# A change to a kernel

A Trainium2 kernel in raw Bass. Each change is traced through the code before it is run; then its result is given, and at the end why.

## The inputs

From the reference program:

~~~python
D_MODEL = 1024
BATCH = 1
SEQ = 1024
DEPTH = 1
CHUNK = 64
HEAD_DIM = 64
PLE_DIM = 256
EPS = 1e-6
A_HEADS = 8
A_KV_HEADS = 2
A_GROUP = A_HEADS // A_KV_HEADS
A_WINDOW = 128
A_BAND_CHUNKS = A_WINDOW // CHUNK
A_WIDTH = A_HEADS * HEAD_DIM
A_QKV = (A_HEADS + 2 * A_KV_HEADS) * HEAD_DIM
B_HEADS = 16
B_HEAD_DIM = 64
B_WIDTH = B_HEADS * B_HEAD_DIM
B_GROUPS = 2
B_STATE = 128
B_CONV = 4
B_XBC = B_WIDTH + 2 * B_GROUPS * B_STATE
B_IN = B_WIDTH + B_XBC + B_HEADS
C_HEADS = 8
C_WIDTH = C_HEADS * HEAD_DIM
C_LEFT_CHUNKS = 8
C_BAND_CHUNKS = C_LEFT_CHUNKS + 1
C_REL_FUTURE = CHUNK - 1
C_REL_PAST = 256
C_REL_SIZE = C_REL_FUTURE + C_REL_PAST + 1
C_QKV = 3 * C_WIDTH
MIX_WIDTH = A_WIDTH + B_WIDTH + C_WIDTH
IN_WIDTH = A_QKV + B_IN + C_QKV
PEER_HEADS = 8
PEER_KEYS = 128
PEER_EXPERTS = PEER_KEYS * PEER_KEYS
PEER_KEY_DIM = 256
PEER_TOPK = 16
PEER_TOKEN_BLOCK = 128
kernel_name = "hybrid_stream_swa_ssd_chunkrel_peer"
~~~

The reference program's inputs, by name, type and shape:

~~~text
x: float32 [1, 1024, 1024]
p: float32 [1, 1, 1024, 256]
mix_norm: float32 [1, 1024]
w_in: float32 [1, 1024, 4880]
a_q_norm: float32 [1, 64]
a_k_norm: float32 [1, 64]
a_sinks: float32 [1, 8]
a_out_norm: float32 [1, 512]
b_conv_w: float32 [1, 4, 1536]
b_conv_b: float32 [1, 1536]
b_dt_bias: float32 [1, 16]
b_a_log: float32 [1, 16]
b_d: float32 [1, 16]
b_out_norm: float32 [1, 1024]
c_q_norm: float32 [1, 64]
c_k_norm: float32 [1, 64]
c_rel_bias: float32 [1, 8, 320]
c_out_norm: float32 [1, 512]
w_out: float32 [1, 2048, 1024]
ffn_norm: float32 [1, 1024]
peer_w_query: float32 [1, 1024, 2048]
peer_sub_keys: float32 [1, 8, 2, 128, 128]
peer_u: float32 [1, 16384, 1024]
peer_v: float32 [1, 16384, 1024]
ple_norm: float32 [1, 1024]
ple_w_gate: float32 [1, 1024, 1024]
ple_w_proj: float32 [1, 256, 1024]
~~~

## The kernel

This version passes the check below. Parts that the changes do not touch are left out, as marked.

~~~python
from contextlib import ExitStack
import numpy as np
import concourse.bass as bass
from concourse import mybir
F32 = mybir.dt.float32
U32 = mybir.dt.uint32
ALU = mybir.AluOpType
ACT = mybir.ActivationFunctionType
AX = mybir.AxisListType
P = 128
SEQ, D = 1024, 1024
TILES = SEQ // P
DCH = D // P
CHUNK, HD = 64, 64
# ... lines 15 to 19 left out
B_WIDTH, B_HEADS, B_GROUPS, B_CONV = 1024, 16, 2, 4
B_HALF = B_WIDTH // B_GROUPS
# ... lines 22 to 30 left out
PH, PK, PKD, TOPK = 8, 128, 256, 16
KK = PH * TOPK
GT = 2
GROUPS = TILES // GT
NG = GT * P
RW, UNIT, WCH = 3, 512, 4
RU, RV, Q = 8, 8, 4
# ... lines 38 to 43 left out
PART = 2 * TOPK
SEG_PARTS = 4
# ... lines 46 to 63 left out
    at = [((i + 0.5) / len(steps), n, i) for n, steps in enumerate(lists) for i in range(len(steps))]
# ... lines 65 to 75 left out
    for n, (_, t) in enumerate(c_items(g, half)):
# ... lines 77 to 150 left out
    turned = [[("y_t", "b", t, half) for half in range(2)] for t in tiles_of(g)]
    mixed = [("y_t", which, t, 0) for which in "ac" for t in tiles_of(g)]
# ... lines 153 to 166 left out
PACE = dict(n1=9.0, n1_t=1.2, p=7.5, p_sum=2.0, root=4.0, a_k=0.7, a_turn=1.2, c_turn=1.2, a_s=4.2, a_t=1.0, a_v=0.7, a_o=4.0, c_s=3.0,
            c_u=1.0, c_v=0.8, c_o=3.5, x=1.5, x_conv=5.4, dt=1.8, dt_soft=2.5, cs=0.4, z=7.5, y_n=8.0, b_seg=1.4, b_turn=5.0, b_cb=1.6,
            b_off=14.7, b_diag=3.0, b_state=2.6, z_gate=4.5, y_t=1.4, b_n=10.0, o=7.5, n2=14.0, n2_t=1.2, q_t=1.2, q_s=1.2)
# ... lines 170 to 218 left out
    for g, (begin, end) in zip(range(1, GROUPS), FRONT_SPANS):
        steps = front_steps(g) + query_steps(g, range(QUERY_UNITS))
        cost = np.cumsum([PACE.get(st[0], 0.2) for st in steps])
        n, first, last = begin, slot_time(begin), slot_time(end)
# ... lines 223 to 248 left out
class Bank:
    def __init__(self, place, before, waits, begin, done):
        self.place, self.n, self.waits, self.begin, self.done = place, before, waits, begin, done
class BankPlan:
    def __init__(self):
        self.filled, self.copied, self.banks, self.used = {}, {}, {}, {}
        self.last, self.held, self.turn = {}, {}, 0
    def take(self, key, pool, width, copies, counted=True, hold=False):
# ... lines 257 to 261 left out
        begin = self.copied.get(name, 0)
        self.banks[key] = Bank(name, self.filled.get(name, 0), waits, begin, begin + copies)
        self.filled[name] = self.filled.get(name, 0) + counted
        self.copied[name] = begin + copies
# ... lines 266 to 305 left out
        elif kind in ("a_s", "c_s"):
# ... lines 307 to 319 left out
        elif kind in ("g_mm", "g_ple") and at[1] == 0:
            plan.take((kind, at[0]), pool, 2, 1, hold=(kind == "g_ple" and at[0] == LAST))
        elif kind in singles:
# ... lines 323 to 331 left out
class Trunk:
    def __init__(self, nc, ctx, io):
# ... lines 334 to 337 left out
        self.bank = plan.banks
# ... lines 339 to 343 left out
        self.ps = ctx.enter_context(nc.psum_tensor("ps", [P, 8, 512], F32))
# ... lines 345 to 354 left out
        self.mix_gain, self.out_gain, self.ple_gain, self.qk_gain, self.sink, rows, taps, self.conv_bias, wdt = self.const_parts()
        self.rows = rows.rearrange("p (j h) -> p j h", h=B_HEADS)
        self.taps = taps.rearrange("p (c j) -> p c j", j=B_CONV)
        self.wdt = wdt.rearrange("p (c n) -> p c n", n=B_HEADS)
# ... lines 359 to 373 left out
        self.from_start = sb("from_start", [P, HB])
# ... lines 375 to 403 left out
        self.xend = cut(7168, 1024)
# ... lines 405 to 416 left out
        self.y_b = arena(2048, 2048).rearrange("p (t n) -> p t n", n=B_WIDTH)
# ... lines 418 to 466 left out
        self.after = dram("after", (SEQ, D))
        self.cs_rows = dram("cs_rows", (GT * B_HEADS, P))
# ... lines 469 to 483 left out
        self.filled = {p: sem(f"filled_{p}") for p in used}
        self.copied = {p: sem(f"copied_{p}") for p in used}
# ... lines 486 to 515 left out
        at, parts = 0, []
# ... lines 517 to 551 left out
def sync_program(nc, sp, k, io):
    x = io["x"][0]
    rows = lambda ap, t: ap[t * P:(t + 1) * P, :]
    pitch = C_NEAR + P
    every = k.c_bias_all.rearrange("q (h m) -> q h m", h=C_HEADS)
    def filled(key):
        b = k.bank[key]
        sp.wait_ge(k.filled[b.place], b.n + 1)
    def copied(key):
        b = k.bank[key]
        sp.wait_ge(k.copied[b.place], b.done)
# ... lines 563 to 572 left out
    def load_x(t):
        sp.dma_start(k.x_in[:, t % 2, :], rows(x, t)).then_inc(k.x_here[t % 2], 16)
    def load_c_bias(g, i):
        sp.dma_start(k.c_bias[:, i % 2, C_FAR:], k.c_bias_all[:, i * C_NEAR:(i + 1) * C_NEAR]).then_inc(k.bias_in[i % 2], 16)
    def begin():
# ... lines 578 to 598 left out
    def before_out(g):
        copied(("y_t", "b", g * GT + GT - 1, 1))
        for lt in range(GT):
            sp.dma_start(k.h_of(g * GT + lt), rows(x, g * GT + lt)).then_inc(k.h_in[lt], 16)
# ... lines 603 to 605 left out
    def keep_tiles(g):
        for t in filter(through_hbm, tiles_of(g)):
            sp.wait_ge(k.un_full, t + 1)
            sp.dma_start(rows(k.stream, t), k.h_of(t)).then_inc(k.h_out, 16)
# ... lines 610 to 614 left out
    def seg_rows(t):
        sp.wait_ge(k.cs_out, 16)
        src = k.cs_rows[t * B_HEADS:(t + 1) * B_HEADS, :].rearrange("h l -> (h l)").partition_broadcast(P)
        sp.dma_start(k.seg_early[t].rearrange("p b n -> p (b n)"), src).then_inc(k.seg1_in if t else k.seg0_in, 16)
    def stream_in(t):
# ... lines 620 to 624 left out
        sp.dma_start(k.tile_io[:, t % 2, :], rows(k.stream, t)).then_inc(k.tile_here, 16)
# ... lines 626 to 630 left out
    def gate_tile(t):
        if t:
            filled(("g_p", t - 1))
        sp.dma_start(k.p_tok, rows(io["p"][0, 0], t)).then_inc(k.p_in, 16)
        if t < LAST - KEPT:
# ... lines 636 to 638 left out
            sp.dma_start(k.hg[:, t % 2, :], rows(k.after, t)).then_inc(k.hg_in[t % 2], 16)
    def store(t):
        if t < LAST:
            sp.wait_ge(k.g_done, t + 1)
            sp.dma_start(rows(k.out, t), k.sum_of(t)).then_inc(k.stored, 16)
            return
        for half in range(2):
            sp.wait_ge(k.g_done, t + 1 + half)
            sp.dma_start(rows(k.out, t)[:, half_of(half)], k.hg[:, t % 2, half_of(half)]).then_inc(k.stored, 16)
    begin()
    for step in whole_program(LATER["SP"]):
# ... lines 650 to 673 left out
        elif kind == "y_t" and at[0] == "b" and at[1] % GT == GT - 1 and at[2]:
# ... lines 675 to 679 left out
        elif kind == "add" and at[0] < LAST - KEPT:
            sp.wait_ge(k.sum_full, at[0] + 1)
            sp.dma_start(rows(k.after, at[0]), k.tile_io[:, at[0] % 2, :]).then_inc(k.after_out, 16)
# ... lines 683 to 692 left out
def gpsimd_program(nc, pool, k, io):
# ... lines 694 to 716 left out
    def gather_u(n):
# ... lines 718 to 726 left out
        row, here, _ = k.u_slot(n)
        nc.gpsimd.indirect_dma_start(row, None, io["peer_u"][0],
                                     bass.IndirectOffsetOnAxis(ap=k.idx_u[:, t % 2, j:j + 1], axis=0)).then_inc(here, 16)
    def gather_v(n):
        m, r = divmod(n, PART)
        column = r % Q * (PART // Q) + r // Q
        if r == 0:
            b = k.bank["rows", m]
# ... lines 735 to 739 left out
        row, here, _ = k.v_slot(n)
# ... lines 741 to 748 left out
def scalar_program(nc, act, k):
    chain = Chain(act, k.act_link)
    act_fn = nc.scalar.activation
    def filled(key):
        b = k.bank[key]
        act.wait_ge(k.filled[b.place], b.n + 1)
        return b, k.place[b.place], k.copied[b.place]
    def copied(key):
        b = k.bank[key]
        act.wait_ge(k.copied[b.place], b.done)
    def root(mean, width):
        return act_fn(mean, mean, ACT.Sqrt, bias=k.eps[:, 0:1], scale=1.0 / width)
    def n1(g):
# ... lines 762 to 764 left out
        if g == 0:
            chain.link(act_fn(k.ms[:, 0:1], k.eps[:], ACT.Sqrt, bias=k.eps[:, 0:1], scale=1.0))
# ... lines 767 to 771 left out
        for lt in range(GT):
            act.wait_ge(k.n1_rs, GT * g + lt + 1)
            act_fn(k.xn[:, lt, :], k.x_in[:, lt, :], ACT.Copy, scale=k.ms[:, lt:lt + 1]).then_inc(k.xn_full, 1)
    def a_bias(g):
# ... lines 776 to 781 left out
        for i in range(A_HEADS):
            slope = float(np.float32(2.0 ** (-8.0 * (i + 1) / A_HEADS)))
            act_fn(k.a_bias[:, i, :], k.dist[:], ACT.Copy, scale=slope).then_inc(k.a_bias_full, 1)
# ... lines 785 to 789 left out
    def project(g, unit, half):
        if half == 0:
            return
        for lt, t in enumerate(tiles_of(g)):
            _, ps, copied_ = filled(("p", g, unit, lt))
            if unit == "akv":
                squares(g, unit, lt, ps[:, 0:P], P, copied_)
                act_fn(k.kn_a[:, lt, :], ps[:, 0:P], ACT.Copy).then_inc(copied_, 1)
                act_fn(k.v_a[:, t % 3, :], ps[:, P:2 * P], ACT.Copy).then_inc(copied_, 1)
            elif unit == "aq":
                squares(g, unit, lt, ps, UNIT, copied_)
                act_fn(k.qn_a[:, lt].rearrange("p a s d -> p s a d"), ps.rearrange("p (s a d) -> p s a d", s=2, d=HD),
                       ACT.Copy).then_inc(copied_, 1)
            elif unit == "cv":
                act_fn(k.v_c[:, t % 6, :], ps, ACT.Copy).then_inc(copied_, 1)
            elif unit in ("ck", "cq"):
                squares(g, unit, lt, ps, UNIT, copied_)
                act_fn(k.cn[:, "kq".index(unit[1]), lt, :], ps, ACT.Copy).then_inc(copied_, 1)
            else:
                act_fn(k.q[:, lt, :], ps, ACT.Copy).then_inc(copied_, 1)
    def head_roots(g, kind):
        last = k.sq_no[g, "aq" if kind == "a" else kind, GT - 1]
        act.wait_ge(k.sq_sum, last + 1)
        at, n = dict(a=(0, 20), ck=(20, 16), cq=(36, 16))[kind]
        root(k.hm[:, at:at + n], HD).then_inc(k.rooted, 1)
    def gains():
        act.wait_ge(k.qk_ready, 2)
    def a_k(g):
        if g == 0:
            gains()
        _, ps, copied_ = filled(("a_k", g))
        for lt, t in enumerate(tiles_of(g)):
            act_fn(k.kT_a[:, t % 3, :], ps[:, lt * P:(lt + 1) * P], ACT.Copy, scale=k.qk_gain[:, 1:2]).then_inc(copied_, 1)
    def a_turn(t):
        _, ps, copied_ = filled(("a_turn", t))
        lt = t % GT
        act_fn(k.qT_a[:, :, lt * P:(lt + 1) * P], ps.rearrange("p (a n) -> p a n", n=P), ACT.Copy, scale=k.qk_gain[:, 0:1]).then_inc(copied_, 1)
    def c_turn(t, kind):
        _, ps, copied_ = filled(("c_turn", t, kind))
        lt = t % GT
        dst, gain = ((k.kT_c[:, :, t % 6, :], k.qk_gain[:, 3:4]) if kind == "ck" else
                     (k.qT_c[:, :, lt * P:(lt + 1) * P], k.qk_gain[:, 2:3]))
        act_fn(dst, ps.rearrange("p (a n) -> p a n", n=P), ACT.Copy, scale=gain).then_inc(copied_, 1)
    def a_s(t, p):
# ... lines 834 to 836 left out
        for side in range(2):
            i = p + 4 * side
            part = k.a_logits[:, o % 2, side, 0:n]
            act_fn(part, part, ACT.Exp, bias=k.a_neg[:, lt, i:i + 1], scale=-1.0, accum_out=k.a_sum[:, lt, i:i + 1]).then_inc(k.a_p_full, 1)
    def copy_turned(key, no, n):
        _, ps, copied_ = filled(key)
        act_fn((k.pT_a if key[0] == "a_t" else k.pT_c)[:, no % 2, 0:n, :], ps[:, 0:n * P].rearrange("p (k n) -> p k n", n=P), ACT.Copy).then_inc(copied_, 1)
    def a_o(t):
        act.wait_ge(k.se_full, t + 1)
        part = k.a_sink[:, t % GT, :]
        act_fn(part, part, ACT.Exp, scale=-1.0).then_inc(k.se_exp, 1)
    def c_s(g, half, n):
# ... lines 849 to 852 left out
        act_fn(part, part, ACT.Exp, bias=k.c_neg[:, lt, i:i + 1], scale=-1.0, accum_out=k.c_sum[:, lt, i:i + 1]).then_inc(k.c_p_full, 1)
    def x_copy(g, c):
        _, ps, copied_ = filled(("x", g, c))
# ... lines 856 to 862 left out
        act_fn(raw[:, 0:B_CONV - 1], k.hist[:, c, :], ACT.Copy).then_inc(k.raw_full, 1)
        act_fn(raw[:, B_CONV - 1:], ps[:, 0:NG], ACT.Copy).then_inc(copied_, 1)
        act_fn(k.xbc[:, c, :], ps[:, 0:NG], ACT.Identity, scale=k.taps[:, c, B_CONV - 1:B_CONV],
               bias=k.conv_bias[:, c:c + 1]).then_inc(copied_, 1)
        act.wait_ge(k.raw_full, o + 1)
        act_fn(k.hist[:, c, :], ps[:, NG - B_CONV + 1:NG], ACT.Copy).then_inc(copied_, 1)
# ... lines 869 to 871 left out
    def dt_soft(g):
        if g == 0:
            act.wait_ge(k.consts_in, 16)
            act_fn(k.rows[:, 1, :], k.rows[:, 1, :], ACT.Exp).then_inc(k.rows_ready, 1)
        act.wait_ge(k.dt_soft, g + 1)
        chain.link(act_fn(k.soft[:, 1, :], k.soft[:, 1, :], ACT.Exp, scale=-1.0))
        act_fn(k.soft[:, 1, :], k.soft[:, 1, :], ACT.Ln, bias=1.0).then_inc(k.dt_exp, 1)
    def cs(g):
        b, ps, copied_ = filled(("cs", g))
        n = GT * B_HEADS
        act_fn(k.cs[:], ps[:, 0:n], ACT.Copy).then_inc(copied_, 1)
        if g == 0:
            act_fn(k.csT[:], ps[0:n, P:2 * P], ACT.Copy).then_inc(copied_, 1)
        act_fn(k.from_start[:], ps[:, 0:n], ACT.Exp).then_inc(copied_, 1)
# ... lines 886 to 888 left out
    def z(t, u):
        _, ps, copied_ = filled(("z", t, u))
        act_fn(k.z_of(t // GT)[:, t % GT, u * UNIT:(u + 1) * UNIT], ps, ACT.Copy).then_inc(copied_, 1)
    def y_n(g):
# ... lines 893 to 901 left out
        for i, part in enumerate(parts):
            act_fn(part, part, ACT.Copy, scale=k.ms[:, 2 + i:3 + i]).then_inc(k.yn_full, 1)
    def b_seg_part(t, i):
        g, lt = divmod(t, GT)
        b, ps, copied_ = filled(("b_seg", t, i))
        if i == 0 and lt == 0:
            act.wait_ge(k.pv_done, k.pv_no["c_v", g, 1, len(c_units(g, 1)) - 1] + 1)
        elif i == 0:
            filled(("b_diag", t - 1, 1))
        heads = B_HEADS // SEG_PARTS
        for j in range(heads):
            hd = i * heads + j
            at = lt * B_HEADS + hd
            last = act_fn(k.seg[:, hd, :], ps[:, j * P:(j + 1) * P], ACT.Relu, bias=k.cs[:, at:at + 1], scale=-1.0)
        last.then_inc(copied_, 1)
        if i == SEG_PARTS - 1:
            act.wait_ge(copied_, b.done)
            act_fn(k.seg, k.seg, ACT.Exp, scale=-1.0).then_inc(k.seg_exp, 1)
    def b_seg(t):
        act.wait_ge(k.seg1_in if t else k.seg0_in, 16)
        lt, seg = t % GT, k.seg_of(t)
        for hd in range(B_HEADS):
            at = lt * B_HEADS + hd
            last = act_fn(seg[:, hd, :], seg[:, hd, :], ACT.Relu, bias=k.cs[:, at:at + 1], scale=-1.0)
# ... lines 926 to 931 stand in the diff
    def z_silu(g):
        for t in tiles_of(g):
            for u in range(2):
                copied(("z", t, u))
        act_fn(k.z_of(g), k.z_of(g), ACT.Silu).then_inc(k.z_full, 1)
    def b_n(t, n):
        act.wait_ge(k.gated, t + n)
        if t >= GT:
            act.wait_ge(k.bn_full, t)
        at = 6 + t % GT
        for i in range(n):
            lt = t % GT + i
            chain.link(act_fn(k.z_of(t // GT)[:, lt, :], k.y_b[:, lt, :], ACT.Square, accum_out=k.ms[:, at + i:at + i + 1]))
        root(k.ms[:, at:at + n], B_WIDTH).then_inc(k.bn_root, 1)
        act.wait_ge(k.bn_rs, norm_no(t) + 1)
        for i in range(n):
            y = k.y_b[:, t % GT + i, :]
            act_fn(y, y, ACT.Copy, scale=k.ms[:, at + i:at + i + 1]).then_inc(k.bn_full, 1)
    def n2(t, n):
        g = t // GT
        for lt in range(t % GT, t % GT + n):
            copied(("o", g, 1, lt))
        for i in range(t, t + n):
            chain.link(act_fn(k.un[:, i % GT, :], k.h_of(i), ACT.Square, accum_out=k.rs[:, i:i + 1]))
        root(k.rs[:, t:t + n], D).then_inc(k.n2_root, 1)
    def hold(t):
        copied(("o", t // GT, 1, 0))
        act.wait_ge(k.after_out, 16 * (t - 1))
        act_fn(k.tile_io[:, t % 2, :], k.h_of(t), ACT.Copy).then_inc(k.tile_held, 1)
    def n2_t(t, half):
        _, ps, copied_ = filled(("n2_t", t, half))
        lt = t % GT
        act_fn(k.uT[:, 4 * half:4 * half + 4, lt * P:(lt + 1) * P], ps.rearrange("p (c n) -> p c n", n=P), ACT.Copy).then_inc(copied_, 1)
    def q_t(t, u):
        _, ps, copied_ = filled(("q_t", t, u))
        act_fn(k.qT[:, t % GT, :], ps, ACT.Copy).then_inc(copied_, 1)
    def q_s(t, u):
        _, ps, copied_ = filled(("q_s", t, u))
        if t >= 2:
            act.wait_ge(k.scores_taken, (t - 2) * PH + 2 * u + 2)
        act_fn(k.scores[:, t % 2, 2 * u:2 * u + 2, :], ps.rearrange("p (h n) -> p h n", h=2), ACT.Copy).then_inc(copied_, 1)
    def g_exp(kk):
# ... lines 974 to 976 left out
        chain.link(act_fn(k.negbest[:], k.best[:, 0:1], ACT.Copy, scale=-1.0))
        act_fn(k.gexp[:], k.best[:], ACT.Exp, bias=k.negbest[:, 0:1], accum_out=k.gsum[:, 0:1]).then_inc(k.gexp_full, 1)
    def turn_f(kk, part):
        if part == 0:
# ... lines 981 to 983 left out
            act_fn(k.top_f[:], k.top_i[:], ACT.Copy).then_inc(k.top_f_full, 1)
        elif part == 1:
            act.wait_ge(k.pair_full, kk + 1)
            act_fn(k.pair_f[:], k.pair_i[:].rearrange("p a b -> p (a b)"), ACT.Copy).then_inc(k.pair_f_full, 1)
        else:
            par, at = kk // PH % 2, kk % PH * TOPK
            act.wait_ge(k.rows_full, kk + 1)
            if kk >= 2 * PH:
                _, here, count = k.u_slot((kk - 2 * PH + 1) * TOPK - 1)
                act.wait_ge(here, count)
            act_fn(k.idx_u[:, par, at:at + TOPK], k.row_f[:, par, at:at + TOPK], ACT.Copy).then_inc(k.idx_full, 1)
    def g_gate(kk):
        act.wait_ge(k.gsum_full, kk + 1)
        at = kk % PH * TOPK
        if kk >= 2 * PH:
            act.wait_ge(k.weights_full, (kk - 2 * PH) // 2 + 1)
        act_fn(k.gates[:, kk // PH % 2, at:at + TOPK], k.gexp[:], ACT.Copy, scale=k.gsum[:, 0:1]).then_inc(k.gates_full, 1)
# ... lines 1001 to 1004 left out
    def w_turn(m):
        _, ps, copied_ = filled(("w_turn", m))
        act_fn(k.wT[:], ps[:, 0:PART], ACT.Copy).then_inc(copied_, 1)
    def rows_of_values(m):
        _, ps, copied_ = filled(("rows", m))
        if m >= 2:
            _, here, count = k.v_slot((m - 1) * PART - 1)
            act.wait_ge(here, count)
        act_fn(k.idx_v[:, m % 2, :], ps[:, 0:PART], ACT.Copy).then_inc(copied_, 1)
    def copy_scaled(key, dst, gains):
        _, ps, copied_ = filled(key)
        for c in range(4):
            act_fn(dst[:, c, :], ps[:, c * P:(c + 1) * P], ACT.Copy, scale=gains[:, c:c + 1]).then_inc(copied_, 1)
    def n1_t(t, half):
        four = slice(4 * half, 4 * half + 4)
        copy_scaled(("n1_t", t, half), k.uT[:, four, t % GT * P:(t % GT + 1) * P], k.mix_gain[:, four])
    def y_t(which, t, half):
        at = dict(a=0, b=4 + 4 * half, c=12)[which]
        copy_scaled(("y_t", which, t, half), k.yT[:, at:at + 4, t % GT * P:(t % GT + 1) * P], k.out_gain[:, at:at + 4])
    def g_t(t, half):
        four = slice(4 * half, 4 * half + 4)
        copy_scaled(("g_t", t, half), k.fT[:, four, :], k.ple_gain[:, four])
    spread = k.spread[:, 32:].rearrange("k (b c q m) -> k b c q m", b=2, c=EDGE, q=Q)
    def spread_weights(b):
# ... lines 1029 to 1033 left out
        for s in range(Q):
            own = slice(s * PART, (s + 1) * PART)
            src = k.wT[own, :].rearrange("k (q c) -> k c q", q=Q)[:, b % 2 * EDGE:(b % 2 + 1) * EDGE, :]
            act_fn(spread[own, b % 2, :, :, s], src, ACT.Copy).then_inc(k.spread_full, 1)
# ... lines 1038 to 1046 left out
        chain.link(act_fn(k.g_square, k.sum_of(t), ACT.Square, accum_out=k.g_ms[:, 0:1]))
        root(k.g_ms[:, 0:1], D).then_inc(k.g_root, 1)
    def g_p(t):
        _, ps, copied_ = filled(("g_p", t))
        act_fn(k.p_T, ps[:, 0:PLE].rearrange("p (c n) -> p c n", n=P), ACT.Copy).then_inc(copied_, 1)
    def g_sig(t):
        b, ps, copied_ = filled(("g_mm", t))
# ... lines 1054 to 1056 left out
        if t < LAST:
            act_fn(k.gate, ps, ACT.Sigmoid, scale=k.g_ms[:, 0:1]).then_inc(copied_, 1)
            return
        for half in range(2):
            act.wait_ge(k.filled[b.place], b.n + 1 + half)
            act_fn(k.gate[:, half_of(half)], ps[:, half_of(half)], ACT.Sigmoid, scale=k.g_ms[:, 0:1]).then_inc(copied_, 1)
    act.wait_ge(k.consts_made, 6)
    for step in whole_program(LATER["ACT"]):
# ... lines 1065 to 1075 left out
            a_turn(*at)
        elif kind == "c_turn":
            c_turn(*at)
        elif kind == "a_s":
            a_s(*at)
        elif kind == "a_t":
            copy_turned(step, k.pv_no["a_v", at[0], at[1]], 2 * min(at[0] + 1, 2))
        elif kind == "a_o":
            a_o(*at)
        elif kind == "c_s":
            c_s(*at)
        elif kind == "c_u":
            copy_turned(step, k.pv_no["c_v", at[0], at[1], at[2]], len(c_units(at[0], at[1])[at[2]]))
        elif kind == "x":
            x_copy(*at)
        elif kind == "x_silu":
            x_silu(*at)
        elif kind == "dt_soft":
            dt_soft(*at)
        elif kind == "cs":
            cs(*at)
        elif kind == "z":
            z(*at)
        elif kind == "y_n":
# ... lines 1100 to 1105 stand in the diff
            z_silu(*at)
        elif kind == "b_n":
            b_n(*at)
        elif kind == "n2":
            n2(*at)
        elif kind == "n2_t":
            n2_t(*at)
        elif kind == "hold":
            hold(*at)
        elif kind == "q_t":
            q_t(*at)
        elif kind == "q_s":
            q_s(*at)
        elif kind == "g_exp":
            g_exp(*at)
        elif kind == "turn_f":
            turn_f(*at)
        elif kind == "g_gate":
            g_gate(*at)
        elif kind == "gelu":
            gelu(*at)
        elif kind == "n1_t" and by_scalar("n1_t", at[0]):
            n1_t(*at)
        elif kind == "y_t" and by_scalar("y_t", at[1]):
            y_t(*at)
        elif kind == "g_t" and by_scalar("g_t", at[0]):
            g_t(*at)
        elif kind == "rows":
# ... lines 1134 to 1144 left out
def vector_program(nc, dve, k):
    chain = Chain(dve, k.dve_link)
    tt, ts, stt = nc.vector.tensor_tensor, nc.vector.tensor_scalar, nc.vector.scalar_tensor_tensor
    heads = lambda ap, d=HD: ap.rearrange("p (h d) -> p h d", d=d)
    spread_heads = lambda ap, n: ap.unsqueeze(2).broadcast_to([P, n, HD])
    by_tile = lambda ap: ap.rearrange("p (t h) -> p t h", h=B_HEADS)
    row_of = lambda j: k.rows[:, j:j + 1, :].broadcast_to([P, GT, B_HEADS])
    def filled(key):
        b = k.bank[key]
        dve.wait_ge(k.filled[b.place], b.n + 1)
        return b, k.place[b.place], k.copied[b.place]
    def copied(key):
        b = k.bank[key]
        dve.wait_ge(k.copied[b.place], b.done)
    def make_c_bias():
# ... lines 1160 to 1162 left out
        chain.link(ts(k.ext[:, 0:far], k.head_row[:, REL_SIZE - 1:REL_SIZE].broadcast_to([C_HEADS, far]), 1.0, None, ALU.mult))
        rest = C_NEAR + P - far - REL_SIZE
        chain.link(ts(k.ext[:, far + REL_SIZE:], k.head_row[:, 0:1].broadcast_to([C_HEADS, rest]), 1.0, None, ALU.mult))
        ts(k.ext, k.ext, k.head_row[:, REL_SIZE - 1:REL_SIZE], -1.0, ALU.subtract, ALU.mult).then_inc(k.ext_made, 1)
    def make_a_bias():
        dve.wait_ge(k.a_dist, 1)
        other = k.cand.rearrange("p a b -> p (a b)")
        chain.link(ts(other, k.dist[:], -1.0, None, ALU.mult))
        chain.link(tt(k.dist[:], k.dist[:], other, ALU.max))
# ... lines 1172 to 1175 left out
    def scale_gains():
        dve.wait_ge(k.consts_in, 16)
        for j in (0, 2):
            ts(k.qk_gain[:, j:j + 1], k.qk_gain[:, j:j + 1], -HD ** -0.5, None, ALU.mult).then_inc(k.qk_ready, 1)
        ts(k.sink, k.sink, -1.0, None, ALU.mult).then_inc(k.sink_turned, 1)
# ... lines 1181 to 1183 left out
    def n1_t(t, half):
        if t == 0 and half == 0:
            dve.wait_ge(k.consts_in, 16)
        _, ps, copied_ = filled(("n1_t", t, half))
        lt = t % GT
        tt(k.uT[:, 4 * half:4 * half + 4, lt * P:(lt + 1) * P], ps.rearrange("p (c n) -> p c n", n=P),
           k.mix_gain[:, 4 * half:4 * half + 4].unsqueeze(2).broadcast_to([P, 4, P]), ALU.mult).then_inc(copied_, 1)
    def square_sums(g, unit):
        for lt in range(GT):
            b = k.bank["p", g, unit, lt]
            at, n = dict(akv=(lt * 10 + 8, 2), aq=(lt * 10, 8), ck=(20 + lt * 8, 8), cq=(36 + lt * 8, 8))[unit]
            dve.wait_ge(k.copied[b.place], b.begin + 1)
            o = k.sq_no[g, unit, lt]
            nc.vector.tensor_reduce(k.hm[:, at:at + n], heads(k.sq[:, o % 2, 0:n * HD]), axis=AX.X, op=ALU.add).then_inc(k.sq_sum, 1)
    def head_roots(g, kind):
        dve.wait_ge(k.rooted, k.root_no["root", g, kind] + 1)
        at, n = dict(a=(0, 20), ck=(20, 16), cq=(36, 16))[kind]
        chain.link(nc.vector.reciprocal(k.hm[:, at:at + n], k.hm[:, at:at + n]))
        for lt in range(GT):
            if kind == "a":
                for unit in ("akv", "aq"):
                    copied(("p", g, unit, lt))
                part = k.kn_a[:, lt, :].rearrange("p (h d) -> p h d", d=HD)
                tt(part, part, spread_heads(k.hm[:, lt * 10 + 8:lt * 10 + 10], 2), ALU.mult).then_inc(k.hn_full, 1)
                part = k.qn_a[:, lt].rearrange("p a s d -> p s a d")
                scale = k.hm[:, lt * 10:lt * 10 + 8].rearrange("p (s a) -> p s a", s=2).unsqueeze(3).broadcast_to([P, 2, 4, HD])
                tt(part, part, scale, ALU.mult).then_inc(k.hn_full, 1)
            else:
                copied(("p", g, kind, lt))
                part = heads(k.cn[:, "kq".index(kind[1]), lt, :])
                tt(part, part, spread_heads(k.hm[:, at + lt * 8:at + lt * 8 + 8], 8), ALU.mult).then_inc(k.hn_full, 1)
    def a_s(t, p):
        _, ps, copied_ = filled(("a_s", t, p))
# ... lines 1217 to 1223 left out
        for side in range(2):
            i = p + 4 * side
            nc.vector.tensor_tensor_reduce(
                out=k.a_logits[:, o % 2, side, 0:n], in0=ps[:, side * 512:side * 512 + n], in1=k.a_bias[:, i, 2 * P - n:],
                scale=1.0, scalar=k.sink[:, i:i + 1], op0=ALU.add, op1=ALU.min, accum_out=k.a_neg[:, lt, i:i + 1]).then_inc(copied_, 1)
    def a_o(t):
# ... lines 1230 to 1232 left out
        tt(k.a_sink[:, lt, :], k.sink[:], k.a_neg[:, lt, :], ALU.subtract).then_inc(k.se_full, 1)
# ... lines 1234 to 1236 left out
        chain.link(tt(total, total, k.a_sink[:, lt, :], ALU.add))
# ... lines 1238 to 1240 left out
        tt(heads(k.y_a[:, lt, :]), heads(k.place[b.place]), spread_heads(total, A_HEADS), ALU.mult).then_inc(k.copied[b.place], 1)
# ... lines 1242 to 1246 left out
    def c_s(g, half, no):
        _, ps, copied_ = filled(("c_s", g, half, no))
# ... lines 1249 to 1253 left out
        nc.vector.tensor_tensor_reduce(
            out=k.c_logits[:, o % 2, 0:n], in0=ps[:, 0:n], in1=k.c_bias[:, i % 2, C_KEYS - n:], scale=1.0, scalar=-NEG,
            op0=ALU.add, op1=ALU.min, accum_out=k.c_neg[:, lt, i:i + 1]).then_inc(copied_, 1)
    def c_o(g, half):
# ... lines 1258 to 1262 left out
        for lt in range(GT):
            ins = tt(heads(k.y_c[:, lt, half * 256:(half + 1) * 256]), heads(k.place[b.place][:, lt * 256:(lt + 1) * 256]),
                     spread_heads(k.c_sum[:, lt, half * 4:half * 4 + 4], 4), ALU.mult)
            ins.then_inc(k.copied[b.place], 1)
    def x_conv(g, c):
# ... lines 1268 to 1270 left out
        for j in range(B_CONV - 1):
            ins = stt(a, k.raw[:, c % 2, j:j + NG], k.taps[:, c, j:j + 1], a, ALU.mult, ALU.add)
# ... lines 1273 to 1275 left out
    def dt(g):
        _, ps, copied_ = filled(("dt", g))
        if g == 0:
            dve.wait_ge(k.consts_in, 16)
        tt(by_tile(k.soft[:, 0, :]), by_tile(ps[:, 0:GT * B_HEADS]), row_of(0), ALU.add).then_inc(copied_, 1)
    def dt_soft(g):
        copied(("dt", g))
        chain.link(ts(k.soft[:, 2, :], k.soft[:, 0, :], 0.0, None, ALU.max))
        stt(k.soft[:, 1, :], k.soft[:, 2, :], 2.0, k.soft[:, 0, :], ALU.mult, ALU.subtract).then_inc(k.dt_soft, 1)
        dve.wait_ge(k.dt_exp, g + 1)
        tt(k.dt[:], k.soft[:, 1, :], k.soft[:, 2, :], ALU.add).then_inc(k.dt_done, 1)
        dve.wait_ge(k.dt_done, g + 1)
        if g == 0:
            dve.wait_ge(k.rows_ready, 1)
        if g >= 2:
            filled(("b_seg", g * GT - 1, SEG_PARTS - 1))
        stt(by_tile(k.dtA[:]), by_tile(k.dt[:]), -1.0, row_of(1), ALU.mult, ALU.mult).then_inc(k.dtA_full, 1)
    def cs(g):
        b, ps, copied_ = filled(("cs", g))
        n = GT * B_HEADS
        dve.wait_ge(copied_, b.begin + (3 if g else 4))
        tt(k.to_end[:], ps[:, 2 * P:2 * P + n], k.cs[:], ALU.subtract).then_inc(copied_, 1)
    def of_heads(table, t, c):
        at = t % GT * B_HEADS + c * 8
        return spread_heads(table[:, at:at + 8], 8)
    def b_turn(t, c):
# ... lines 1302 to 1308 stand in the diff
        tt(heads(k.cbm, P), heads(ps[:, 2 * P:4 * P], P), k.tri[:].unsqueeze(1).broadcast_to([P, B_GROUPS, P]), ALU.mult).then_inc(copied_, 1)
    def b_off(t, c):
        g, o = t // GT, t * B_GROUPS + c
        b, ps, copied_ = filled(("b_off", t, c))
# ... lines 1313 to 1319 stand in the diff
            copied(("b_cb", t))
        part = k.seg_of(t)[:, c * 8:c * 8 + 8, :]
        tt(part, part, k.cbm[:, c * P:(c + 1) * P].unsqueeze(1).broadcast_to([P, 8, P]), ALU.mult).then_inc(k.m_full, 1)
        dve.wait_ge(copied_, b.done)
        copied(("b_turn", t, c))
        y = k.y_b[:, t % GT, cols]
        tt(y, y, k.xend[:, cols], ALU.add).then_inc(k.off_added, 1)
        dve.wait_ge(k.off_added, o + 1)
        tt(heads(k.xend[:, cols]), heads(k.xdt[:, cols]), of_heads(k.to_end, t, c), ALU.mult).then_inc(k.xend_full, 1)
    def b_diag(t, c):
        _, ps, copied_ = filled(("b_diag", t, c))
        y = k.y_b[:, t % GT, c * B_HALF:(c + 1) * B_HALF]
        tt(y, ps, y, ALU.add).then_inc(copied_, 1)
    def b_state(t, c):
        _, ps, copied_ = filled(("b_state", t, c))
        dve.wait_ge(k.state_full, t * B_GROUPS + c + 1)
        part = k.state[:, c * B_HALF:(c + 1) * B_HALF]
        tt(part, ps, part, ALU.add).then_inc(copied_, 1)
    def z_gate(t):
        dve.wait_ge(k.z_full, t // GT + 1)
        for c in range(B_GROUPS):
            copied(("b_diag", t, c))
        y = k.y_b[:, t % GT, :]
        tt(y, y, k.z_of(t // GT)[:, t % GT, :], ALU.mult).then_inc(k.gated, 1)
    def y_t(which, t, half):
        _, ps, copied_ = filled(("y_t", which, t, half))
        lt = t % GT
        at = dict(a=0, b=4 + 4 * half, c=12)[which]
        tt(k.yT[:, at:at + 4, lt * P:(lt + 1) * P], ps.rearrange("p (c n) -> p c n", n=P),
           k.out_gain[:, at:at + 4].unsqueeze(2).broadcast_to([P, 4, P]), ALU.mult).then_inc(copied_, 1)
    def o_half(g, c, lt):
        _, ps, copied_ = filled(("o", g, c, lt))
        dve.wait_ge(k.h_in[lt], 16 * (g + 1))
        h = k.h_of(g * GT + lt)[:, c * UNIT:(c + 1) * UNIT]
        tt(h, ps, h, ALU.add).then_inc(copied_, 1)
# ... lines 1355 to 1358 left out
    def n2(t, n):
# ... lines 1360 to 1366 left out
        for lt in range(t % GT, t % GT + n):
            stt(k.un[:, lt, :], k.h_of(g * GT + lt), k.rs[:, g * GT + lt:g * GT + lt + 1], k.gain_row[:], ALU.mult, ALU.mult).then_inc(k.un_full, 1)
# ... lines 1369 to 1374 left out
    def top(kk, step):
# ... lines 1376 to 1387 left out
        elif step == 2:
            dve.wait_ge(k.scores_taken, kk + 1)
            chain.link(tt(k.cand, k.top[:, 0, :].unsqueeze(2).broadcast_to([P, TOPK, TOPK]),
# ... lines 1391 to 1401 left out
        elif step == 4:
# ... lines 1403 to 1405 left out
            chain.link(tt(k.hot[:], k.pair_f[:].unsqueeze(2).broadcast_to([P, 2 * TOPK, TOPK]),
# ... lines 1407 to 1409 left out
            chain.link(tt(by_side, by_side, k.top_f[:].unsqueeze(2).broadcast_to([P, 2, TOPK, TOPK]), ALU.mult))
            chain.link(nc.vector.tensor_reduce(k.halves[:], by_side, axis=AX.X, op=ALU.add))
        else:
            par, at = kk // PH % 2, kk % PH * TOPK
            if kk >= 2 * PH:
                b = k.bank["rows", (kk - 2 * PH) // 2]
                dve.wait_ge(k.filled[b.place], b.n + 1)
                dve.wait_ge(k.idx_full, kk - 2 * PH + 1)
            stt(k.row_f[:, par, at:at + TOPK], k.halves[:, 0, :], float(PK), k.halves[:, 1, :], ALU.mult, ALU.add).then_inc(k.rows_full, 1)
# ... lines 1419 to 1421 left out
    def keep_un(t):
# ... lines 1423 to 1431 left out
        stt(k.un_ps, k.tile_io[:, t % 2, :], k.rs[:, t:t + 1], k.gain_row[:], ALU.mult, ALU.mult).then_inc(k.un_kept, 1)
    def dot(n):
# ... lines 1434 to 1438 left out
        nc.vector.tensor_tensor_reduce(out=row, in0=row, in1=k.un_ps, scale=1.0, scalar=0.0, op0=ALU.mult, op1=ALU.add,
                                       accum_out=k.dots[:, t % 2, j:j + 1]).then_inc(k.u_free, 1)
    def weigh(m):
# ... lines 1442 to 1446 left out
        t, part = m // PARTS, slice(m % PARTS * PART, (m % PARTS + 1) * PART)
        tt(k.weights[:, part], k.dots[:, t % 2, part], k.gates[:, t % 2, part], ALU.mult).then_inc(k.weights_full, 1)
    def add_values(t):
# ... lines 1450 to 1456 left out
        if t < LAST:
            place = k.sum_of(t) if t >= LAST - KEPT else k.tile_io[:, t % 2, :]
            tt(place, k.acc_ps, k.tile_io[:, t % 2, :], ALU.add).then_inc(k.sum_full, 1)
            return
        dve.wait_ge(k.stored, 16 * LAST)
        for half in range(2):
            cols = half_of(half)
            tt(k.hg[:, LAST % 2, cols], k.acc_ps[:, cols], k.tile_io[:, LAST % 2, cols], ALU.add).then_inc(k.sum_full, 1)
    def g_t(t, half):
        _, ps, copied_ = filled(("g_t", t, half))
        tt(k.fT[:, half * 4:half * 4 + 4, :], ps.rearrange("p (c n) -> p c n", n=P),
           k.ple_gain[:, half * 4:half * 4 + 4].unsqueeze(2).broadcast_to([P, 4, P]), ALU.mult).then_inc(copied_, 1)
    def g_out(t):
        b, ps, copied_ = filled(("g_ple", t))
        if t == LAST:
            mixed = k.bank["g_mm", t]
            for half in range(2):
                cols = half_of(half)
                dve.wait_ge(k.copied[mixed.place], mixed.begin + 1 + half)
                tt(k.gate[:, cols], ps[:, cols], k.gate[:, cols], ALU.mult).then_inc(copied_, 1)
                dve.wait_ge(copied_, b.begin + 1 + half)
                tt(k.hg[:, t % 2, cols], k.hg[:, t % 2, cols], k.gate[:, cols], ALU.add).then_inc(k.g_done, 1)
            return
        copied(("g_mm", t))
        tt(k.gate, ps, k.gate, ALU.mult).then_inc(copied_, 1)
        dve.wait_ge(copied_, b.done)
        tt(k.sum_of(t), k.sum_of(t), k.gate, ALU.add).then_inc(k.g_done, 1)
    for step in whole_program(LATER["DVE"]):
# ... lines 1485 to 1520 left out
        elif kind == "b_turn":
            b_turn(*at)
        elif kind == "b_cb":
            b_cb(*at)
        elif kind == "b_off":
            b_off(*at)
# ... lines 1527 to 1535 left out
        elif kind == "y_t" and not by_scalar("y_t", at[1]):
            y_t(*at)
# ... lines 1538 to 1559 left out
def tensor_program(nc, pe, k):
# ... lines 1561 to 1571 left out
    def copied(key):
        b = k.bank[key]
        pe.wait_ge(k.copied[b.place], b.done)
# ... lines 1575 to 1578 left out
    def cols(t):
        return slice(t % GT * P, (t % GT + 1) * P)
    def n1_t(t, half):
        pe.wait_ge(k.xn_full, t + 1)
        ps, filled = open_(("n1_t", t, half))
# ... lines 1584 to 1587 left out
    def project(g, unit, half):
        if unit == "akv":
# ... lines 1590 to 1593 left out
            for lt, t in enumerate(tiles_of(g)):
                ps, filled = open_(("p", g, unit, lt))
                for c in range(DCH):
                    last = mm(ps[:, 0:2 * P], k.uT[:, c, cols(t)], w[:, c, :], start=(c == 0), stop=(c == DCH - 1))
# ... lines 1598 to 1607 left out
        for lt, t in enumerate(tiles_of(g)):
            ps, filled = again(("p", g, unit, lt)) if half else open_(("p", g, unit, lt))
            for c in range(WCH):
                last = mm(ps, k.uT[:, half * WCH + c, cols(t)], w[:, c, :], start=(half == 0 and c == 0), stop=(half == 1 and c == WCH - 1))
# ... lines 1612 to 1617 left out
        ps, filled = open_(("a_k", g))
# ... lines 1619 to 1624 left out
        ps, filled = open_(("a_turn", t))
# ... lines 1626 to 1630 left out
        ps, filled = open_(("c_turn", t, kind))
# ... lines 1632 to 1637 left out
    def a_s(t, p):
        copied(("a_turn", t))
        copied(("a_k", t // GT))
        ps, filled = open_(("a_s", t, p))
        for n, kt in enumerate(a_keys(t)):
            for side in range(2):
                half = slice(side * HD, (side + 1) * HD)
                at = side * 512 + n * P
                last = mm(ps[:, at:at + P], k.qT_a[half, p, cols(t)], k.kT_a[half, kt % 3, :], start=True, stop=True)
# ... lines 1647 to 1650 left out
        ps, filled = open_(("a_t", t, p))
# ... lines 1652 to 1657 left out
    def a_v(t, p):
        copied(("a_t", t, p))
        ps, _ = open_(("a_out", t)) if p == 0 else again(("a_out", t))
        no, n = k.pv_no["a_v", t, p], len(a_keys(t))
        for side in range(2):
            i = p + 4 * side
            for j, kt in enumerate(a_keys(t)):
                last = mm(ps[:, i * HD:(i + 1) * HD], k.pT_a[:, no % 2, side * n + j, :], k.v_a[:, kt % 3, side * HD:(side + 1) * HD],
                          start=(j == 0), stop=(j == n - 1))
        last.then_inc(k.pv_done, 1)
    def y_t(which, t, half):
        g = t // GT
        if which == "b":
            pe.wait_ge(k.bn_full, t + 1)
            src = k.y_b[:, t % GT, half * 512:(half + 1) * 512]
# ... lines 1673 to 1675 left out
        ps, filled = open_(("y_t", which, t, half))
# ... lines 1677 to 1679 left out
    def c_s(g, half, no):
# ... lines 1681 to 1683 left out
        ps, filled = open_(("c_s", g, half, no))
        side = slice(i % 2 * HD, (i % 2 + 1) * HD)
        for n, kt in enumerate(c_keys(t)):
            last = mm(ps[:, n * P:(n + 1) * P], k.qT_c[side, i // 2, cols(t)], k.kT_c[side, i // 2, kt % 6, :], start=True, stop=True)
# ... lines 1688 to 1692 left out
        ps, filled = open_(("c_u", g, half, u))
# ... lines 1694 to 1697 left out
    def c_v(g, half, u):
# ... lines 1699 to 1703 left out
        ps, _ = again(("c_out", g, half)) if u else open_(("c_out", g, half))
        no = k.pv_no["c_v", g, half, u]
        for j, (n, kt) in enumerate(parts):
            i, t = items[n]
            at = t % GT * 256 + i % 4 * HD
            last = mm(ps[:, at:at + HD], k.pT_c[:, no % 2, j, :], k.v_c[:, kt % 6, i * HD:(i + 1) * HD],
# ... lines 1710 to 1713 left out
        ps, filled = open_(("x", g, c))
# ... lines 1715 to 1717 left out
    def dt(g):
        if g == 0:
            pe.wait_ge(k.consts_in, 16)
        ps, filled = open_(("dt", g))
        for lt in range(GT):
            for c in range(DCH):
                last = mm(ps[:, lt * B_HEADS:(lt + 1) * B_HEADS], k.uT[:, c, lt * P:(lt + 1) * P], k.wdt[:, c, :],
                          start=(c == 0), stop=(c == DCH - 1))
        last.then_inc(filled, 1)
    def cs(g):
        pe.wait_ge(k.dtA_full, g + 1)
        ps, filled = open_(("cs", g))
        n = GT * B_HEADS
# ... lines 1731 to 1734 left out
    def b_seg(t, i):
        ps, filled = open_(("b_seg", t, i))
        heads = B_HEADS // SEG_PARTS
        for j in range(heads):
            at = t % GT * B_HEADS + i * heads + j
            last = mm(ps[:, j * P:(j + 1) * P], k.dtA[:, at:at + 1].broadcast_to([P, P]), k.tri[:], start=True, stop=True)
        last.then_inc(filled, 1)
    def b_turn(t, c):
        pe.wait_ge(k.silu_full, t // GT + 1)
        ps, filled = open_(("b_turn", t, c))
        for j in range(4):
            last = turn(ps[:, j * P:(j + 1) * P], k.xbc[:, 4 * c + j, cols(t)], ident)
        last.then_inc(filled, 1)
    def b_cb(t):
        ps, filled = open_(("b_cb", t))
        for c in range(B_GROUPS):
            turn(ps[:, c * P:(c + 1) * P], k.xbc[:, 8 + c, cols(t)], ident)
        for c in range(B_GROUPS):
            last = mm(ps[:, (2 + c) * P:(3 + c) * P], k.xbc[:, 8 + c, cols(t)], k.xbc[:, 8 + B_GROUPS + c, cols(t)], start=True, stop=True)
        last.then_inc(filled, 1)
    def half_of_b(c):
        return slice(c * B_HALF, (c + 1) * B_HALF)
    def b_off(t, c):
        if t:
            copied(("b_state", t - 1, c))
        else:
            pe.wait_ge(k.zeroed, 3)
        ps, filled = open_(("b_off", t, c))
        mm(ps, k.xbc[:, 8 + B_GROUPS + c, cols(t)], k.state[:, half_of_b(c)], start=True, stop=True).then_inc(filled, 1)
    def b_diag(t, c):
        pe.wait_ge(k.m_full, t * B_GROUPS + c + 1)
        ps, filled = open_(("b_diag", t, c))
        for j in range(8):
            hd = c * 8 + j
            last = mm(ps[:, j * HD:(j + 1) * HD], k.seg_of(t)[:, hd, :], k.xdt[:, hd * HD:(hd + 1) * HD], start=True, stop=True)
        last.then_inc(filled, 1)
    def b_state(t, c):
        pe.wait_ge(k.xend_full, t * B_GROUPS + c + 1)
        copied(("b_cb", t))
        ps, filled = open_(("b_state", t, c))
        mm(ps, k.bnat[:, c * P:(c + 1) * P], k.xend[:, half_of_b(c)], start=True, stop=True).then_inc(filled, 1)
    def z(t, u):
        w = [block(t // GT, U_Z + 2 * u + half) for half in range(2)]
        ps, filled = open_(("z", t, u))
        for c in range(DCH):
            last = mm(ps, k.uT[:, c, cols(t)], w[c // WCH][:, c % WCH, :], start=(c == 0), stop=(c == DCH - 1))
        last.then_inc(filled, 1)
    def o(g, c, part):
        w = block(g, U_O + o_order(g).index((c, part)))
        if c == 0:
            for t in tiles_of(g):
                copied(("y_t", *(("a", t, 0), ("c", t, 0), ("b", t, 0), ("b", t, 1))[part]))
        for lt, t in enumerate(tiles_of(g)):
            ps, filled = again(("o", g, c, lt)) if part else open_(("o", g, c, lt))
            for j in range(WCH):
                last = mm(ps, k.yT[:, k.o_chunks[part] + j, cols(t)], w[:, j, :], start=(part == 0 and j == 0), stop=(part == 3 and j == WCH - 1))
# ... lines 1791 to 1796 left out
        ps, filled = open_(("n2_t", t, half))
# ... lines 1798 to 1803 left out
        ps, filled = open_(("q_t", t, u))
# ... lines 1805 to 1810 left out
        ps, filled = open_(("q_s", t, u))
# ... lines 1812 to 1819 left out
    def rows_of_values(m):
        pe.wait_ge(k.rows_full, 2 * (m + 1))
        ps, filled = open_(("rows", m))
# ... lines 1823 to 1825 left out
        ps, filled = open_(("w_turn", m))
        turn_part(ps, k.weights[:, m % PARTS * PART:(m % PARTS + 1) * PART]).then_inc(filled, 1)
    def values(t, c):
# ... lines 1829 to 1836 left out
        for j in range(Q):
            _, here, count = k.v_slot(t * P + c * Q + j)
            pe.wait_ge(here, count)
        for half in range(2):
            for j in range(Q):
                row, _, _ = k.v_slot(t * P + c * Q + j)
# ... lines 1843 to 1848 left out
        ps, filled = open_(("g_p", t))
# ... lines 1850 to 1859 left out
        ps, filled = open_(("g_t", t, half))
# ... lines 1861 to 1869 left out
        ps, filled = again(("g_mm", t))
# ... lines 1871 to 1881 left out
        ps, filled = again(("g_ple", t))
# ... lines 1883 to 1958 left out
def build(nc, io, out):
    with ExitStack() as ctx:
# ... lines 1961 to 1964 left out
        def _(sp):
            sync_program(nc, sp, k, io)
        @block.gpsimd
        def _(pool):
            gpsimd_program(nc, pool, k, io)
        @block.scalar
        def _(act):
            scalar_program(nc, act, k)
        @block.vector
        def _(dve):
            vector_program(nc, dve, k)
        @block.tensor
        def _(pe):
            tensor_program(nc, pe, k)
_INS = ["x", "p", "c_rel_bias", "ffn_norm", "peer_u", "peer_v", "ple_w_gate", "ple_w_proj"]
def weight_blocks(w_in, w_out, w_query):
    rows = WCH * P
# ... lines 1982 to 1985 left out
    for at in [0, c0 + C_WIDTH, c0, c0 + 2 * C_WIDTH]:
# ... lines 1987 to 2018 left out
~~~

## The check

Each version is built for the chip and then run in the instruction-level simulator with its race detector on. The run must end, and the outputs must be finite and agree with the reference within bounds. A version can fail by a data race, a semaphore race, a deadlock, NaN or inf, wrong values, a read of memory that it has not written, or a refusal by the build. The simulator fills memory that was never written with NaN and refuses most reads of bytes that still belong to an earlier tile. The race detector takes semaphore waits and drains, with what follows from them, as order. Queue order serves between TensorE's matmuls and transposes, except in the row-tile case below; on another engine it does not order a compute instruction's write after an earlier compute instruction's read, whatever the distance. It also counts as data races, when nothing orders them, two engines on one PSUM bank and 32-partition quadrant, reads included; two matmuls from different row tiles of one tiling mode into one bank and quadrant; and two Pool instructions in which different Q7 cores both read or both write the same 16 partitions, the cores being counted from each operand's start partition. A wait on an engine's compute instruction covers its earlier compute instructions. Most reads of SBUF or PSUM bytes last written under another tensor's name are refused, padding included.

## Change 1, to the kernel above

~~~diff
--- before.py
+++ after.py
@@ -926,6 +926,19 @@
         last.then_inc(k.seg_rel, 1)
         act.wait_ge(k.seg_rel, t + 1)
         act_fn(seg, seg, ACT.Exp, scale=-1.0).then_inc(k.seg_exp, 1)
+    def scale_heads(dst, ps, table, at):
+        for j in range(8):
+            cols = slice(j * HD, (j + 1) * HD)
+            last = act_fn(dst[:, cols], ps[:, cols], ACT.Copy, scale=table[:, at + j:at + j + 1])
+        return last
+    def b_turn(t, c):
+        b, ps, copied_ = filled(("b_turn", t, c))
+        copied(("y_t", "b", t - GT, 1))
+        act.wait_ge(copied_, b.begin + 1)
+        scale_heads(k.y_b[:, t % GT, c * B_HALF:(c + 1) * B_HALF], ps, k.rows[:, 2, :], c * 8).then_inc(copied_, 1)
+    def b_off(t, c):
+        _, ps, copied_ = filled(("b_off", t, c))
+        scale_heads(k.xend[:, c * B_HALF:(c + 1) * B_HALF], ps, k.from_start, t % GT * B_HEADS + c * 8).then_inc(copied_, 1)
     def b_cb(t):
         _, ps, copied_ = filled(("b_cb", t))
         act_fn(k.bnat, ps[:, 0:2 * P], ACT.Copy).then_inc(copied_, 1)
@@ -1100,6 +1113,10 @@
             y_n(*at)
         elif kind == "b_seg":
             (b_seg if at[0] < GT else b_seg_part)(*at)
+        elif kind == "b_turn" and at[0] >= GT:
+            b_turn(*at)
+        elif kind == "b_off" and at[0] >= GT:
+            b_off(*at)
         elif kind == "b_cb":
             b_cb(*at)
         elif kind == "z_silu":
@@ -1302,7 +1319,8 @@
         _, ps, copied_ = filled(("b_turn", t, c))
         cols = slice(c * B_HALF, (c + 1) * B_HALF)
         tt(heads(k.xdt[:, cols]), heads(ps), of_heads(k.dt, t, c), ALU.mult).then_inc(copied_, 1)
-        tt(heads(k.y_b[:, t % GT, cols]), heads(ps), spread_heads(k.rows[:, 2, c * 8:c * 8 + 8], 8), ALU.mult).then_inc(copied_, 1)
+        if t < GT:
+            tt(heads(k.y_b[:, t % GT, cols]), heads(ps), spread_heads(k.rows[:, 2, c * 8:c * 8 + 8], 8), ALU.mult).then_inc(copied_, 1)
     def b_cb(t):
         b, ps, copied_ = filled(("b_cb", t))
         dve.wait_ge(copied_, b.begin + 1)
@@ -1313,7 +1331,8 @@
         if c == 0:
             dve.wait_ge(k.tables_full, g + 1)
         cols = slice(c * B_HALF, (c + 1) * B_HALF)
-        tt(heads(k.xend[:, cols]), heads(ps), of_heads(k.from_start, t, c), ALU.mult).then_inc(copied_, 1)
+        if t < GT:
+            tt(heads(k.xend[:, cols]), heads(ps), of_heads(k.from_start, t, c), ALU.mult).then_inc(copied_, 1)
         tt(heads(k.state[:, cols]), heads(k.state[:, cols]), of_heads(k.whole, t, c), ALU.mult).then_inc(k.state_full, 1)
         if c == 0:
             dve.wait_ge(k.seg_exp, t + 1)
~~~

### Trace

1. Hunks in order.
- ACT gains `scale_heads` (eight 64-column Copies with a [P,1] scale), `b_turn` (reads the b_turn bank, writes `y_b`) and `b_off` (reads the b_off bank and `from_start`, writes `xend`).
- ACT dispatch: both run for `at[0] >= GT`, so for t = 2..7.
- DVE `b_turn`: the `y_b` multiply now runs only for t < 2; the `xdt` multiply stays.
- DVE `b_off`: the `xend` multiply now runs only for t < 2; the `state` multiply stays.

2. Shapes and legality. `ps` is one 512-column bank; `B_HALF` = 512 and `HD` = 64, so j = 0..7 covers columns 0..511. For `b_turn` the table is `k.rows[:, 2, :]`, 16 wide, and `at + j` runs 0..7 (c=0) and 8..15 (c=1). For `b_off` the index is `t % GT * 16 + c * 8 + j`: t=2 c=0 gives 0..7, t=5 c=1 gives 24..31. The `cs` step writes `from_start` from `ps[:, 0:n]` with n = 32, so 31 is inside. A Copy from PSUM to SBUF with a per-partition scale already stands in `copy_scaled`. The Trainium skill's ScalarE page gives `func(scale * in + bias)` with pointer scales, so the products are the ones DVE formed.

3. Counts on the banks. `take` sets `done = begin + copies`, and the diff leaves the plan alone. At t=0 b_turn receives two DVE increments. At t=2 it receives one from DVE (`xdt`) and one from ACT on the last of eight Copies; t=7 is the same. b_off receives one from DVE at t=0,1 and one from ACT from t=2. Totals do not change. Does the single increment on the eighth Copy cover the first seven? The check says a wait on an engine's compute instruction covers its earlier compute instructions, so it does.

4. Two engines read the b_turn bank. Can ACT and DVE be in it together? ACT executes `act.wait_ge(copied_, b.begin + 1)`. After `filled`, the earlier holder's copies are in, and the only increment that can reach begin+1 is DVE's `tt(heads(k.xdt...)).then_inc(copied_, 1)`. DVE's read therefore ends before ACT's first Copy, and the guard also orders the two increments. In b_off for t >= 2 DVE no longer touches `ps`, so only ACT reads it.

5. `y_b`, written by ACT at (t, c). Old users of slot t%2 include tile t-2's: DVE `b_off`'s add, `b_diag` and `z_gate`, ACT `b_n`, then PE's y_t turns. For t=2 ACT executes `copied(("y_t", "b", 0, 1))`; for t=7, `("y_t","b",5,1)`; no index is negative. That copy follows PE's half-1 turn, and PE's y_t waited `k.bn_full`, incremented by ACT's own final scaling of `y_b`. Half 0 is listed before half 1, so PE's earlier read is covered too. `b_n` waits `gated`, which follows DVE's last write. These old accesses form one chain to the new write.

6. Next users of `y_b`. DVE's b_off has `copied(("b_turn", t, c))` directly before `tt(y, y, k.xend[:, cols], ALU.add)`. That count now includes ACT's increment, so the add sees ACT's `y_b`. It also still covers `xdt`, because ACT's increment came after DVE's.

7. `xend`, written by ACT at (t, c). The previous reader is PE `b_state(t-1, c)`. PE `b_off(t, c)` waits `copied(("b_state", t - 1, c))`, and DVE increments that only after reading the matmul's result. At t=2, c=0 the chain is `xend_full`, b_state(1,0), its copy, b_off(2,0), `filled`, ACT. DVE's own add and rewrite of `xend` at t-1 precede `xend_full`, so they are inside it. Afterwards DVE waits `dve.wait_ge(copied_, b.done)` before the add, and `off_added` before overwriting `xend`. Read, write and overwrite are all ordered.

8. `from_start` is now written and read by ACT. Program order alone would not make the pointer operand safe: the Trainium skill's VectorE page reports a ScalarE accumulator output read stale as the next operation's scale without a semaphore. DVE used to have `k.tables_full`; ACT's b_off waits only `filled`. What else is there? DVE `cs(g)` waits `b.begin + (3 if g else 4)`, and the printed ACT increments are `cs` and `from_start` for g > 0, the remaining one lying in left-out lines. That wait therefore covers `from_start`. DVE's later `xdt` multiply increments b_turn, and ACT waits for that in its own `b_turn` before b_off. The chain ACT cs, DVE cs, DVE xdt, ACT b_turn, ACT b_off closes it when DVE's cs step precedes its b_turn. A second cover is `act.wait_ge(copied_, b.done)` at the end of `b_seg_part`, a wait on a later ACT instruction. The step lists are left out, but cs feeds `b_seg_part`.

9. Overwriting `from_start` in the next group: ACT reads it in b_off(3,1), then ACT writes it in cs(2). DVE's b_off(3,1) waits the ACT increment. If DVE's dt_soft(2) follows, `dtA_full`, PE cs and `filled` carry that back to ACT. The position of dt_soft is in left-out lines. The previous DVE reader needed ordering before the same write, and its printed copy count is now raised by ACT's read.

10. `rows[:, 2, :]` comes from the constants; ACT waits `k.consts_in` in `dt_soft(0)` and rewrites only row 1. No byte of row 2 changes.

11. Waits lost with the removed DVE multiplies: the `state` multiply still follows DVE's `filled(b_off)` and `tables_full`, so PE's read of `state` is finished. `b_diag` needs `y_b` after the add, and DVE waited `off_added` for that.

12. Deadlock. ACT b_turn(t,c) waits DVE xdt, which waits PE. DVE b_off(t,0) waits ACT b_off(t,0). The sharp question is `b_seg_part(3, 0)`, which holds ACT until `filled(("b_diag", 2, 1))`. That needs DVE b_off(2,0) and (2,1), now needing ACT's b_turn(2,·) and b_off(2,0). If ACT's list put b_seg(3,0) ahead of b_off(2,0), ACT would block itself. ACT's `b_cb(2)` already had to precede it, since DVE b_off waits `copied(("b_cb", t))`. Whether b_off(2,·) also does depends on the left-out step lists and `LATER`; a tile-by-tile order puts b_off before b_diag and the next b_seg. The same holds for y_t(t-2) before b_turn(t). The printed lines show no cycle.

13. Weighing. No fault is established. The riskiest new access is ACT's read of `from_start` as a scale, closed by DVE's cs wait together with ACT's `act.wait_ge(copied_, b.begin + 1)` in b_turn. The remaining doubt is queue placement of b_seg against b_off, which would be a hang, and arena overlaps in unprinted lines. The forecast is that the version should pass.

Verdict before the run: it passes the check (chance of passing: 78 in 100).

### Result

The version passed the check.

## Why change 1 passed

A near version failed with a data race:

~~~text
PsumBankConflict: PSUM bank conflict (core 0): DVE READ(ps) and the earlier Activation READ(ps) both use PSUM bank 3, partitions 0-31, and nothing orders them: the earlier instruction is Activation instruction #569 and engine DVE is only synchronized with Activation instructions through #549.
Prior Instruction I-9839 : ACT Activation out=[dt.float32@front_set+20928:[[26118, 128], [1, 64]]] in=[dt.float32@ps_set+1984:[[4096, 128], [1, 64]], 0, dt.float32@consts_set+83:[[280, 128], [1, 1]], 0] func=ActivationFunctionType.Copy  update:S[copied_b3]++1
[cut]
~~~

From that version to this one:

~~~diff
--- before.py
+++ after.py
@@ -933,5 +933,7 @@
         return last
     def b_turn(t, c):
-        _, ps, copied_ = filled(("b_turn", t, c))
+        b, ps, copied_ = filled(("b_turn", t, c))
+        copied(("y_t", "b", t - GT, 1))
+        act.wait_ge(copied_, b.begin + 1)
         scale_heads(k.y_b[:, t % GT, c * B_HALF:(c + 1) * B_HALF], ps, k.rows[:, 2, :], c * 8).then_inc(copied_, 1)
     def b_off(t, c):
~~~

From t = 2 on, two engines read one b_turn bank: DVE's `xdt` multiply and ACT's eight Copies into `y_b`. `filled` only shows that TensorE has finished, so it releases both readers together. The line that separates them is `act.wait_ge(copied_, b.begin + 1)`. DVE's `xdt` increment is the only one that can bring the bank to that value, so DVE's read has ended before ACT's first Copy.

The near version lacks that wait, and its message shows the result: a DVE read and an earlier Activation read on PSUM bank 3, with nothing ordering them. The ACT instruction I-9839 is a Copy of 64 columns from `ps_set+1984`. Since 1984 − 3·512 = 448 = 7·64, it is the j = 7 Copy, and it updates `copied_b3`. It is likely ACT's `b_turn`, and the DVE read likely the `xdt` multiply; the DVE instruction is cut off.

The rule, from the check and the message, is that two reads of one bank and quadrant by different engines conflict. The PSUM page agrees that ScalarE and VectorE reads collide on trn2.

The added `copied(("y_t", "b", t - GT, 1))` guards the reuse of `y_b`; no run shows its absence alone.

The trace in hindsight. The forecast was right, and step 4 decided it: it names both readers of the bank and the begin+1 wait. By the printed waits, the `filled(("b_diag", 2, 1))` of step 12 needs ACT's `b_turn(2,0)` and `b_off(2,0)`; DVE increments `m_full` for (2,1) before it reaches `copied(("b_turn", t, c))`, so that wait does not itself ask for `b_turn(2,1)` there.

Step 13 ranks `from_start` as the riskiest access, while the near version broke on the bank of step 4. Steps 8, 9 and 12 rested partly on left-out step lists. The pass settles, for the simulator, the hang doubted in step 12, the overwrite of `from_start` in step 9, and the arena overlaps.

To carry over. When one of two reads of a PSUM bank moves to another engine, check that a wait on the first reader's increment separates them, because the fill semaphore alone lets both read together.
